# A change to a kernel

A Trainium2 kernel in raw Bass. Each change is traced through the code before it is run; then its result is given, and at the end why.

## The inputs

From the reference program:

~~~python
D_MODEL = 1024
BATCH = 1
SEQ = 256
DEPTH = 1
N_META = 16
BLOCK = 128
LEAD_PAD = BLOCK - N_META
SB_HEAD_DIM = 64
SB_WIDTH = D_MODEL // 2
SB_HEADS = SB_WIDTH // SB_HEAD_DIM
HG_HEAD_DIM = 128
HG_WIDTH = D_MODEL - SB_WIDTH
HG_HEADS = HG_WIDTH // HG_HEAD_DIM
MIX_WIDTH = SB_WIDTH + HG_WIDTH
IN_SPLITS = [SB_WIDTH, SB_WIDTH, SB_WIDTH, HG_WIDTH, HG_WIDTH, HG_WIDTH, HG_WIDTH]
IN_PROJ_WIDTH = sum(IN_SPLITS)
N_GROUPS = 4
EXPERTS_PER_GROUP = 8
N_EXPERTS = N_GROUPS * EXPERTS_PER_GROUP
TOP_K_IN_GROUP = 2
EXPERT_FF = D_MODEL // 2
MOE_BLOCK = 128
EPS = 1e-6
DEPTH_2 = 2
N_MEM = 256
HEAD_DIM = 64
MAIN_W = 3 * D_MODEL // 4
N_HEADS = MAIN_W // HEAD_DIM
MEM_HEADS = 4
MEM_W = D_MODEL - MAIN_W
MEM_HEAD_DIM = MEM_W // MEM_HEADS
MIX_W = MAIN_W + MEM_W
NSA_KV_HEADS = 1
NSA_KV_W = NSA_KV_HEADS * HEAD_DIM
CMP_LEN = 32
CMP_STRIDE = 16
CMP_HIDDEN = 4 * HEAD_DIM
SLC_BLOCK = 64
SLC_TOPK = 16
WINDOW = 512
NSA_Q_CHUNK = 64
FORCE_SCORE = 1.0e4
MOBA_BLOCK = 256
def setup_inputs(seed=0):
    out = dict(first_inputs(seed))
    for name, value in second_inputs(seed + 1).items():
        if name != "x":
            out[name + "_2"] = value
    return out
def setup_inputs(seed=0):
    import zlib
    import numpy as np
    out = dict(_drawn_inputs(seed))
    spreads = {}
    factors = {'hg_gain': 3.282,
     'g_ffn': 2.777,
     'b_router_group': 7.214,
     'b_router_expert': 6.059,
     'g_final': 2.701,
     'a_cmp_pe_k_2': 8.0,
     'a_cmp_w1_k_2': 3.085,
     'a_cmp_w2_k_2': 3.262,
     'a_cmp_pe_v_2': 6.098,
     'a_w_mem_kv_2': 2.828,
     'b_w_mem_kv_2': 2.88,
     'ffn_conv_b_2': 8.0}
    for name, (base, spread) in spreads.items():
        noise = np.random.default_rng([zlib.crc32(name.encode()), seed]).standard_normal(out[name].shape)
        drawn = base * np.exp(spread * noise) if base else spread * noise
        out[name] = jnp.asarray(drawn.astype(out[name].dtype))
    for name, factor in factors.items():
        out[name] = (out[name] * factor).astype(out[name].dtype)
    return out
~~~

## The kernel

This version passes the check below. Parts that the changes do not touch are left out, as marked.

~~~python
from contextlib import ExitStack
import concourse.bass as bass
import numpy as np
from concourse import mybir
F32 = mybir.dt.float32
BF16 = mybir.dt.bfloat16
U8 = mybir.dt.uint8
I32 = mybir.dt.int32
ALU = mybir.AluOpType
ACT = mybir.ActivationFunctionType
AX = mybir.AxisListType
P = 128
T = 256
TB = T // P
D = 1024
KT = D // P
META = 16
S1 = META + T
UNIT = 4096
RING = 6
HALF = 512
# ... lines 22 to 24 left out
EXPERTS = GROUPS * PER_GROUP
# ... lines 26 to 28 left out
MEM = 256
MEM_PAIRS = 2
SCALE = HD ** -0.5
CMP_LEN, CMP_STRIDE, CMP_HID = 32, 16, 256
N_CMP = (T - CMP_LEN) // CMP_STRIDE + 1
CMP_PAD = 16
BUCKETS, MAX_DIST = 32, 128
D_FF = 2816
# ... lines 37 to 44 left out
DUOS = EXPERTS // 2
# ... lines 46 to 48 left out
LAST_QUAD = DUOS // 2 - 2
SPARES = 4
# ... lines 51 to 54 left out
ARENA = 17340
DMA_SCRATCH = 8192
SCRATCH = 5
LOGITS = 8
# ... lines 59 to 69 left out
def bucket_table():
    def rows(dist):
# ... lines 72 to 81 left out
def ring_units():
    order = [("w_in", c) for c in (4, 3, 0, 1, 2)] + [("scratch", 0), ("w_in", 5), ("w_in", 6), ("w_out", 0), ("w_out", 1)]
# ... lines 84 to 91 stand in the diff
    start = len(order)
# ... lines 93 to 97 left out
    for i, key in enumerate(late):
# ... lines 99 to 103 left out
class Jobs:
    def __init__(self, banks):
        self.jobs, self.at, self.banks = [], {}, banks
    def add(self, name, engine, n):
        self.at[name] = len(self.jobs)
        self.jobs += [engine] * n
    def add_part(self, name, i, engine):
        self.at[name, i] = len(self.jobs)
        self.jobs.append(engine)
    def number(self, name, i=0):
        return self.at[name, i] if (name, i) in self.at else self.at[name] + i
    def bank(self, name, i=0):
        return self.number(name, i) % self.banks
# ... lines 117 to 124 left out
def beside(i):
    return {0: [("hgi", 0)], 2: [("hgi", 1)], 4: [("hgi", 2)], 5: [("hgis", 0)], 6: [("s0", 0), ("s1", 0), ("hgg", 0)], 7: [("ohg", 0)],
            9: [("hgg", 1)], 10: [("ohg", 1)]}.get(i, [])
# ... lines 128 to 141 stand in the diff
    return [("b_qm", 0), ("b_k", 0), ("step", 0), ("b_q", 0), ("step", 1), ("b_v", 0), ("step", 2), ("b_v", 1), ("step", 3), ("step", 4),
# ... lines 143 to 145 left out
def plan_jobs():
# ... lines 147 to 151 left out
    for what, i in first_block_order():
# ... lines 153 to 161 left out
        for what, part in beside(i):
            j.add_part(what, part, emptier(what, part))
    for what, part in last_rows():
        j.add_part(what, part, emptier(what, part))
    def add_normed(name):
        for tb in range(TB):
            j.add_part(name, 2 * tb, "A")
            if tb == 0:
# ... lines 170 to 179 stand in the diff
            for part in range(2):
                j.add_part(what, part, "V" if what == "cmp_l" else "A")
        elif what not in ("step", "summed", "last"):
# ... lines 183 to 186 left out
    for what, i in second_attention():
# ... lines 188 to 192 left out
def attention_units():
    units = []
    for layer in range(2):
# ... lines 196 to 202 left out
        memory = [(layer, "mem", pair, tb, 2 * pair) for pair in range(MEM_PAIRS) for tb in range(TB)]
        units += memory + main
    return units
def build(nc, x, meta_tokens, lb_logits, g_mix, w_in, sb_gain, hg_gain, w_out, g_ffn, w_router_group,
# ... lines 207 to 211 left out
    units, first_unit = ring_units()
    jobs = plan_jobs()
    att = attention_units()
    with ExitStack() as ctx:
        def sb(name, shape, dt=F32):
            return ctx.enter_context(nc.sbuf_tensor(name, shape, dt))
        def sem(name):
            return ctx.enter_context(nc.semaphore(name))
        bank = [ctx.enter_context(nc.psum_tensor(f"bank{i}", [P, HALF], F32)) for i in range(8)]
        ring = sb("ring", [P, RING, UNIT])
        X = sb("X", [P, TB, D])
        R = sb("R", [P, TB, D])
        wide_rows = sb("wide_rows", [P, KT * S1 + 2 * D])
        XT = wide_rows[:, 0:KT * S1].rearrange("p (k t) -> p k t", t=S1)
        rowvec = wide_rows[:, KT * S1:].rearrange("p (a d) -> p a d", d=D)
        arena_and_mem = sb("arena", [P, ARENA + UNIT // 2])
        arena = arena_and_mem[:, 0:ARENA]
        mem_kv = arena_and_mem[:, ARENA:].rearrange("p (a b c) -> p a b c", b=2, c=MEM)
        km, vm = [mem_kv[:, i] for i in range(2)], [mem_kv[:, 2 + i] for i in range(2)]
        ident = sb("ident", [P, P])
# ... lines 232 to 237 left out
        tri = sb("tri", [P, P])
# ... lines 239 to 242 left out
        w_router = sb("w_router", [P, KT, 36])
# ... lines 244 to 284 left out
        scratch = ring[:, SCRATCH, :]
        sbq = scratch[:, 0:4 * T].rearrange("p (a b) -> p a b", b=T)
        sbmask = scratch[:, 4 * T:4 * T + 2 * S1].rearrange("p (a b) -> p a b", b=S1)
# ... lines 288 to 296 stand in the diff
        dist_sb = arena[0:BUCKETS + 1, at_hgi:at_hgi + DIST_REV + DIST_FWD]
# ... lines 298 to 340 left out
        h_sums = [mem_kv[:, i].rearrange("p a b -> p (a b)").rearrange("p (s t) -> p s t", t=P) for i in (0, 2)] + [
            ab[2].rearrange("p (s t) -> p s t", t=P)]
# ... lines 343 to 353 stand in the diff
        squared, squares_read = sem("squared"), sem("squares_read")
# ... lines 355 to 361 left out
        job_done = sem("job_done")
# ... lines 363 to 374 left out
        moe = {k: sem(f"moe_{k}") for k in ("picks", "gathered", "taken", "gate_up", "silu", "hidden", "turned",
                                            "turned_copied", "down", "row", "extra_known", "gated", "combined")}
# ... lines 377 to 387 left out
        ln_done, normed = sem("ln_done"), sem("normed")
# ... lines 389 to 398 left out
        half_unit = UNIT // 2
# ... lines 400 to 404 left out
        x_half = X[:, :, :].rearrange("p b d -> p (b d)")
        w_at = {}
# ... lines 407 to 413 stand in the diff
            return 32 if units[n][0][:-1] == "ffn_in" else 16
        def use_count(n):
            return sum(arrivals(m) for m in range(n % RING, n + 1, RING))
        emptied = {"A": emptied_a, "V": emptied_v}
        def to_fill(pe, name, i=0):
            n = jobs.number(name, i)
            if n >= jobs.banks:
                engine, count = jobs.emptied(n - jobs.banks)
                pe.wait_ge(emptied[engine], count)
            return bank[n % jobs.banks]
        def filled(engine, name, i=0):
# ... lines 425 to 427 left out
        def wait_emptied(engine, name, i=0):
            who, count = jobs.emptied(jobs.number(name, i))
            engine.wait_ge(emptied[who], count)
        def wait_weights(pe, key):
            n = w_at[key]
            pe.wait_ge(landed[n % RING], use_count(n))
            return ring[:, n % RING, :]
# ... lines 435 to 447 left out
        for u, key in enumerate(att):
# ... lines 449 to 486 left out
        def weights_landed(engine, layer, what, j):
            n = ffn_at(layer, what, j)
            engine.wait_ge(landed[n % RING], use_count(n))
        head_parts = ((SB_HEADS, SB_D, 30), (HG_HEADS, P, 38))
        block = ctx.enter_context(nc.Block())
        @block.sync
# ... lines 493 to 500 stand in the diff
                "cmp_k": lambda c: kmaj(a_cmp_w1_k_2[0]),
                "cmp_v": lambda c: kmaj(a_cmp_w1_v_2[0]),
                "a_out": lambda c: kmaj(a_w_out_2[0, :, c * HALF:(c + 1) * HALF]),
                "kv": lambda c: kmaj(shared_w_kv_2[:, c * HALF:(c + 1) * HALF]),
                "b_in": lambda c: kmaj(b_w_in_2[0, :, c * HALF:(c + 1) * HALF]),
                "b_out": lambda c: kmaj(b_w_out_2[0, :, c * HALF:(c + 1) * HALF]),
# ... lines 507 to 513 stand in the diff
                last_job["w_in", c] = job
            for c, job in ((0, ("a_q", 1)), (1, ("a_kv", 1)), (2, ("a_v", 0))):
                last_job["a_in", c] = job
            for c, job in ((0, ("b_k", 1)), (1, ("b_k", 2)), (2, ("b_v", 3))):
                last_job["kv", c] = job
            for c, job in ((0, ("b_q", 1)), (1, ("b_q", 2))):
                last_job["b_in", c] = job
            for c in range(2):
                for w in ("a_out", "b_out"):
                    last_job[w, c] = (w, 2 + c)
            def wait_read(n):
# ... lines 525 to 532 stand in the diff
                    sp.wait_ge(job_done, jobs.number(*last_job[what, c]) + 1)
                elif what == "moe":
                    sp.wait_ge(moe["down" if c >= 4 else "gate_up"], 2 * (DUOS - 1 if c < SPARES else DUOS))
# ... lines 536 to 543 left out
            def load(n):
                what, c = units[n]
                if arrivals(n) == 0:
# ... lines 547 to 555 stand in the diff
                    for h in range(2):
                        sp.dma_start(dst[:, :, h, :], w[:, :, h, c * 256:(c + 1) * 256]).then_inc(landed[n % RING], 16)
                    return
                elif what[:-1] == "ffn_out":
                    rows = slice(c * 4 * P, min((c + 1) * 4 * P, D_FF))
                    src = kmaj(ffn_w_out_2[int(what[-1]), rows, :])
                    dst = slot(n, src.shape[1], src.shape[2])
                elif what == "moe":
                    name, half = FIRST_DUO[c]
                    dst = ring[:, n % RING, :].rearrange("p (r m) -> p r m", r=2)
                    src = experts[name][0].rearrange("e (p k) n -> p e (k n)", p=P)[:, 0:2, half * half_unit:(half + 1) * half_unit]
                else:
                    src = simple[what](c)
                    dst = slot(n, src.shape[1], src.shape[2])
                sp.dma_start(dst, src).then_inc(landed[n % RING], 16)
# ... lines 571 to 576 left out
            def next_unit(u, pair, spared):
                dst, arrived = place_of(u, spared)
                src = expert(u, pair)
                sp.dma_start(dst if isinstance(pair, int) else dst.rearrange("p (e m) -> p e m", e=1), src).then_inc(arrived, 16)
            def used_up(u, pairs):
                sp.wait_ge(moe["down" if u >= 4 else "gate_up"], pairs * 2)
# ... lines 583 to 605 left out
            base = first_unit["moe"]
# ... lines 607 to 618 left out
            sp.wait_ge(job_done, jobs.number("router", 1) + 1)
# ... lines 620 to 622 left out
            sp.dma_start(x_half, expert(4, 1, slice(0, half_unit))).then_inc(x_in, 16)
# ... lines 624 to 627 left out
            for u, (name, half) in enumerate(FIRST_DUO[:SPARES]):
                sp.wait_ge(moe["down" if name == "down" else "gate_up"], half + 1)
                next_unit(u, 2, False)
# ... lines 631 to 645 stand in the diff
            even_pair(LAST_QUAD, range(SPARES))
            sp.wait_ge(moe["extra_known"], 1)
            more = sp.value_load(extra[0:1, 0:1], min_val=0, max_val=PASSES - 1)
            with sp.If(more > 0):
                for u in range(6):
                    n = base + u
                    sp.wait_ge(landed[n % RING], use_count(n) - (0 if u < SPARES else 32))
                with sp.Fori(0, more) as p:
                    with sp.Fori(0, DUOS) as i:
                        sp.wait_ge(ov["done"], p * DUOS + i + 1)
# ... lines 656 to 658 left out
                sp.wait_ge(ov["done"], more * DUOS + 1)
                for u in range(6):
                    sp.dma_start(ring[:, (base + u) % RING, :], expert(u, DUOS - 2 if u < SPARES else DUOS - 3)).then_inc(ov_back, 16)
            even_pair(LAST_QUAD, range(SPARES, 6))
            for units_of, pairs, upper_in in (((0, 1, 2, 3), DUOS - 2, last_upper_in), ((4, 5), DUOS - 1, last_down_in)):
                for half in range(2):
                    for u in units_of:
                        used_up(u, pairs)
# ... lines 667 to 673 stand in the diff
            for i, (tb, cut) in enumerate(((0, slice(0, D)), (1, slice(0, HALF)), (1, slice(HALF, D)))):
                sp.wait_ge(ln_done, 8 + i)
                sp.dma_start(out[0, tb * P:(tb + 1) * P, cut], X[:, tb, cut]).then_inc(stored, 16)
            sp.wait_ge(stored, 16 * 3)
        @block.tensor
        def _(pe):
            def transposes(name, i, pairs):
                out_bank = to_fill(pe, name, i)
                for (rows, at, n), src in pairs:
                    last = pe.transpose(out_bank[0:rows, at:at + n], src, ident[0:n, 0:n])
                last.then_inc(job_done, 1)
            def product(dst, pairs):
                for k, (lhsT, rhs) in enumerate(pairs):
                    last = pe.matmul(dst, lhsT, rhs, start=k == 0, stop=k == len(pairs) - 1)
                return last
            def keep_awake(n, at):
                for _ in range(n):
                    pe.matmul(bank[at][:, :], zeros[:, 0:P], zeros[:, :], start=True, stop=True)
# ... lines 692 to 695 left out
            def turn_block(name, tb, ahead):
# ... lines 697 to 714 stand in the diff
                for r in range(2):
# ... lines 716 to 735 left out
            def distances(i):
                at, n = ((0, DIST_REV), (DIST_REV, DIST_FWD))[i]
                pe.wait_ge(dist_ready, 1)
# ... lines 739 to 760 stand in the diff
                w = w_in_unit(c)
                b = to_fill(pe, name, i)
                for r in range(1 if wide else 2):
                    m, n, src = (i, S1, slice(0, S1)) if wide else (2 * i + r, T, slice(META, S1))
                    last = product(b[:, r * T:r * T + n], [(w[:, k, m * P:(m + 1) * P], XT[:, k, src]) for k in range(KT)])
                last.then_inc(job_done, 1)
            def rows_job(name, i, c):
                w = w_in_unit(c)
                b = to_fill(pe, name, i)
                if i < 2:
                    at = META + i * P
                    product(b[:, :], [(XT[:, k, at:at + P], w[:, k, :]) for k in range(KT)]).then_inc(job_done, 1)
# ... lines 773 to 1070 left out
            def moe_down(e, i, first=False):
                for half in range(2):
# ... lines 1073 to 1078 left out
                    else:
                        arrived(e, "down", half, i)
                        w = of_pair(e or "first", "down", half)
                    outputs(e, half, w).then_inc(moe["down"], 1)
# ... lines 1083 to 1095 stand in the diff
                moe_gate_up(2, 1, i)
                moe_turn(2, i)
                moe_down(2, i)
# ... lines 1099 to 1104 left out
            moe_turn(0, 0)
# ... lines 1106 to 1112 stand in the diff
            more = pe.value_load(extra[0:1, 0:1], min_val=0, max_val=PASSES - 1)
            with pe.If(more > 0):
                with pe.Fori(0, more) as p:
                    with pe.Fori(0, DUOS // 2) as i:
                        pe.wait_ge(ov["picks"], p + 1)
                        pe.wait_ge(ov["done"], p * DUOS + i * 2 + 1)
                        gather(i, ov["gathered"]).then_inc(ov["gathered"], 1)
                        pe.wait_ge(ov["taken"], p * (DUOS // 2) + i + 1)
                        for r in range(2):
                            pe.wait_ge(ov["loaded"], p * (96 * DUOS) + i * 192 + 96 * (r + 1))
# ... lines 1123 to 1125 left out
                            pe.wait_ge(ov["gated"], p * (DUOS // 2) + i + 1)
# ... lines 1127 to 1136 left out
                pe.wait_ge(ov["taken"], more * (DUOS // 2) + 1)
                pe.wait_ge(ov["gated"], more * (DUOS // 2) + 1)
# ... lines 1139 to 1148 left out
            keep_awake(2, 0)
            moe_down(e, 0)
# ... lines 1151 to 1159 stand in the diff
                    _, kind, pair, tb, h = att[u]
# ... lines 1161 to 1171 left out
                def scores(together):
# ... lines 1173 to 1178 stand in the diff
                    before = together[0] - 1
# ... lines 1180 to 1204 left out
                def value_parts(u, seg):
# ... lines 1206 to 1209 left out
                    pairs = []
# ... lines 1211 to 1228 left out
                def values(together):
                    kind = att[together[0]][1]
                    if kind == "moba":
                        wait_emptied(pe, "b_v", 1 if att[together[0]][2] < 2 else 3)
# ... lines 1233 to 1240 stand in the diff
                        if first:
                            pe.wait_ge(at_oc, g)
                    if kind == "nsa":
                        sides = []
                        for u in together:
                            dst, pairs = value_parts(u, 0)
# ... lines 1247 to 1253 left out
                def step(i):
# ... lines 1255 to 1260 left out
                        trans(older[-1])
# ... lines 1262 to 1268 stand in the diff
                if c not in wa:
                    wa[c] = wait_weights(pe, ("a_in", c))[:, 0:KT * (A_CUTS[c + 1] - A_CUTS[c])].rearrange("p (k n) -> p k n", k=KT)
                return lambda k: wa[c][:, k, at - A_CUTS[c]:at - A_CUTS[c] + n]
# ... lines 1272 to 1276 left out
            def tiles(name, job, w_of_tiles):
                b = to_fill(pe, name, job)
# ... lines 1279 to 1289 stand in the diff
                    twice(b, T, a_cols(1024 if i else 832, 64)).then_inc(job_done, 1)
# ... lines 1291 to 1295 left out
            def compressed(what):
                if what == "cmp_h":
                    pe.wait_ge(cmp_in, 1)
                    wc = [wait_weights(pe, (key, 0)).rearrange("p (j n) -> p j n", n=CMP_HID) for key in ("cmp_k", "cmp_v")]
# ... lines 1300 to 1305 left out
                elif what == "cmp_hT":
                    wait_emptied(pe, "cmp_h")
                    for kv in range(2):
                        b = to_fill(pe, "cmp_hT", kv)
                        rows = slice(32 * kv, 32 * kv + N_CMP)
# ... lines 1311 to 1351 left out
            for what, i in first_attention():
# ... lines 1353 to 1357 left out
                elif what == "last":
                    for job in range(4):
# ... lines 1360 to 1368 stand in the diff
                def up_sums(u, i, at, weights, columns):
# ... lines 1370 to 1377 left out
                def summed(rows, i):
                    return lambda k: rows[:, i, k * P:(k + 1) * P]
                def first_columns(u, j):
                    weights_landed(pe, layer, "in", u // 2)
                    up_sums(u, j, 0, as_loaded(u, 0, j), turned(j, 0))
                def up(u):
# ... lines 1384 to 1406 left out
                    up_sums(u, 1, 1, summed(s, 3), turned(1, 1)).then_inc(ph["tile"], 1)
                def down(p, which):
# ... lines 1409 to 1414 left out
                def pair_summed(p):
                    if p < 2:
                        pe.wait_ge(ph["h_sums"], p + 1)
# ... lines 1418 to 1445 stand in the diff
                    if p % 2 == 0:
                        weights_landed(pe, layer, "out", p // 2)
                    pe.wait_ge(ph["hidden"], 2 * p + 2)
                    if p == 0:
                        pe.wait_ge(ph["summed"], FFT - 3)
# ... lines 1451 to 1453 left out
                        pe.wait_ge(ph["summed"], FFT - 1)
# ... lines 1455 to 1551 left out
        def _(act):
            step = chained(act, act_step)
            def empty(name, i, *moves):
                b = filled(act, name, i)
                for dst, src, func in moves:
                    last = act.activation(dst, src(b), func)
                last.then_inc(emptied_a, 1)
# ... lines 1559 to 1701 left out
            mixed_squares(1, 1)
# ... lines 1703 to 1711 stand in the diff
            def empty_normed(name, gain, bias, k_norm=None):
                if k_norm is not None:
                    norm_root(k_norm, 0)
                for tb in range(TB):
                    for j in range(2 - tb):
                        b = filled(act, name, 2 * tb + j)
                        for r in range(4):
                            k = 4 * j + r
                            dst, src = XT[:, k, tb * P:(tb + 1) * P], b[:, r * P:(r + 1) * P]
                            if bias is None:
                                last = act.activation(dst, src, ACT.Copy, scale=gain[:, k:k + 1])
                            else:
                                last = act.activation(dst, src, ACT.Identity, scale=cols[:, gain + k:gain + k + 1],
                                                      bias=cols[:, bias + k:bias + k + 1])
# ... lines 1726 to 1733 stand in the diff
# ... lines 1734 to 1743 left out
            def moe_turned(e, i, first=False):
                act.wait_ge(moe["turned"], i * 2 + (e + 1))
# ... lines 1746 to 1760 stand in the diff
# ... lines 1761 to 1769 left out
            moe_quad(LAST_QUAD)
# ... lines 1771 to 1778 stand in the diff
                for n, signal in ((0, y_squared), (1, sq_ready)):
                    act.activation(R[:, tb, n * HALF:(n + 1) * HALF], bank[4 + 2 * tb + n][:, :], ACT.Square,
                                   accum_out=sm(604 + 2 * tb + n, 1)).then_inc(signal, 1)
# ... lines 1782 to 1789 stand in the diff
            empty_normed("xTa", cols[:, PACK["g_final"][0]:PACK["g_final"][0] + KT], None)
# ... lines 1791 to 1812 left out
            def first_other(what, i):
# ... lines 1814 to 1847 left out
                elif what == "a_qm":
                    empty("a_qm", 0, (qmT[:, :, :], pair, ACT.Copy))
# ... lines 1850 to 1857 stand in the diff
# ... lines 1858 to 1860 left out
            def ffn(layer):
# ... lines 1862 to 1864 left out
                def keep_first(u):
                    act.wait_ge(ph["tile"], u + 1)
                    if u >= 2:
                        act.wait_ge(ph["summed"], u - 1)
# ... lines 1869 to 2227 left out
            def moe_quad(i, first=False, rows_taken=False):
                if not rows_taken:
                    moe_row(0, i, first)
                moe_hidden(1, i, first)
                moe_taken(1, i)
                moe_gated(1, i)
                moe_row(1, i, first)
                moe_hidden(2, i)
# ... lines 2236 to 2425 left out
                def add(tb, n):
                    b = filled(dve, name, 2 * tb + n)
                    if (name, tb, n) == ("b_out", 1, 1):
                        dve.wait_ge(last_out, 1)
                    v = X[:, tb, n * HALF:(n + 1) * HALF]
                    count_emptied(stt(v, v, ALPHA, b[:, :], ALU.mult, ALU.add))
                    emptied_self()
                return add
            def add_y(name):
                first = phase_sems[name]["first"]
# ... lines 2436 to 2440 left out
                def add(tb, n):
                    if (tb, n) == (0, 0):
                        dve.wait_ge(phase_sems[name]["kept"], FFT + 1)
                        stt(rows(0, 0), rows(0, 0), ALPHA, product(1), ALU.mult, ALU.add)
                        dve.wait_ge(first, 2)
                        step(tt(u2, u2, product(6), ALU.add))
                        stt(rows(0, 1), rows(0, 1), ALPHA, u2, ALU.mult, ALU.add)
                        step(stt(both, both, ALPHA, halves(u2), ALU.mult, ALU.add))
                        dve.wait_ge(first, 3)
                        tt(rows(0, 1), rows(0, 1), product(5), ALU.add)
                        tt(rows(1, 1), rows(1, 1), product(5), ALU.add)
                        dve.wait_ge(first, 4)
                        step(tt(rows(0, 0), rows(0, 0), product(2), ALU.add))
                    elif (tb, n) == (0, 1):
                        dve.wait_ge(first, 5)
                        step(tt(rows(0, 1), rows(0, 1), product(3), ALU.add))
                    elif (tb, n) == (1, 1):
                        dve.wait_ge(first, 6)
                        step(tt(both, both, halves(product(7)), ALU.add))
                    else:
                        dve.wait_ge(first, 7)
                        step(tt(rows(1, 0), rows(1, 0), product(4), ALU.add))
# ... lines 2463 to 2543 left out
        def _(pool):
# ... lines 2545 to 2591 left out
            def gated_norm(tb):
                wait_emptied(pool, "ohg", tb)
                rows = R[:, tb, HALF:2 * HALF]
# ... lines 2595 to 2599 left out
                pool.tensor_tensor(rows, rows, hgg[:, tb, :], ALU.mult).then_inc(gated_normed, 1)
# ... lines 2601 to 2605 left out
            pool.wait_ge(job_done, jobs.number("mT1", 1) + 1)
# ... lines 2607 to 2610 left out
            def load_rowvec(*vectors):
# ... lines 2612 to 2617 stand in the diff
            for t in (pc, vz, hidT):
# ... lines 2619 to 2701 left out
~~~

## The check

Each version is built for the chip and then run in the instruction-level simulator with its race detector on. The run must end, and the outputs must be finite and agree with the reference within bounds. A version can fail by a data race, a semaphore race, a deadlock, NaN or inf, wrong values, a read of memory that it has not written, or a refusal by the build. The simulator fills memory that was never written with NaN and refuses most reads of bytes that still belong to an earlier tile.

## Change 1, to the kernel above

~~~diff
--- before.py
+++ after.py
@@ -84,8 +84,8 @@
     first = {"moe": len(order)}
     order += [("moe", u) for u in range(len(DUO_UNITS))]
     first["second"] = len(order)
-    order += [("mem", 0), ("mem_kv_a", 0), ("a_in", 0), ("a_in", 1), ("a_in", 2), ("cmp_k", 0)]
-    order += [("mem", 1), ("a_out", 0), ("cmp_v", 0), ("mem_kv_b", 0), ("a_out", 1)]
+    order += [("a_in", 0), ("a_in", 1), ("a_in", 2), ("cmp_k", 0), ("cmp_v", 0), ("free", 5)]
+    order += [("a_out", 0), ("free", 1), ("free", 2), ("a_out", 1), ("free", 4)]
     def ffn(layer):
         first[f"ffn{layer}"] = len(order)
         order.extend([(f"ffn_in{layer}", j) for j in range(STEPS_F)] + [(f"ffn_out{layer}", j) for j in range((STEPS_F + 1) // 2)])
@@ -128,14 +128,12 @@
 def last_rows():
     return [("mT0", 0), ("mT0", 1), ("w_out0", 0), ("mT1", 0), ("mT1", 1), ("w_out0", 1), ("x2T0", 0), ("w_out1", 0), ("x2T0", 1),
             ("w_out1", 1), ("x2T1", 0), ("x2T1", 1), ("router", 0), ("router", 1), ("cbT", 0)]
-def between(name, tb):
-    return {("xTa", 0): [("mem_a", 0)], ("xTa", 1): [("mem_a", 1)], ("xTf0", 0): [("mem_b", 2)], ("xTf0", 1): [("mem_b", 3)]}.get((name, tb), [])
 def emptier(what, i):
     return "V" if what in ("s1", "w_out0", "w_out1", "router") or (what, i) == ("x2T1", 1) else "A"
 def first_attention():
-    return [("a_q", 0), ("a_kv", 0), ("a_q", 1), ("a_q", 2), ("a_kv", 1), ("cmp_h", 0), ("a_qm", 0), ("cmp_hT", 0), ("step", 0),
-            ("a_v", 0), ("cmp_kv", 0), ("step", 1), ("mem_a", 2), ("cmp_l", 0), ("mem_a", 3), ("step", 2), ("mem_b", 0), ("step", 3),
-            ("step", 4), ("mem_b", 1), ("step", 5), ("cmp_pT", 0), ("step", 6), ("summed", 6), ("step", 7), ("step", 8), ("summed", 7),
+    return [("a_qm", 0), ("a_kv", 0), ("step", 0), ("a_q", 0), ("step", 1), ("cmp_h", 0), ("step", 2), ("a_q", 1), ("cmp_hT", 0),
+            ("step", 3), ("a_v", 0), ("cmp_kv", 0), ("a_q", 2), ("cmp_l", 0), ("a_kv", 1), ("step", 4), ("step", 5), ("cmp_pT", 0),
+            ("step", 6), ("summed", 6), ("step", 7), ("step", 8), ("summed", 7),
             ("step", 9), ("step", 10), ("summed", 0), ("step", 11), ("step", 12), ("summed", 1), ("step", 13), ("step", 14), ("step", 15),
             ("summed", 2), ("step", 16), ("step", 17), ("summed", 3), ("step", 18), ("step", 19), ("last", 0)]
 def second_attention():
@@ -170,10 +168,7 @@
                 j.add_part(name, 1, "A")
             else:
                 j.add(name + "_last", "V", 1)
-            for what, part in between(name, tb):
-                j.add_part(what, part, "A")
     j.add("pos", "V", 1)
-    j.add("memT", "A", 4)
     add_normed("xTa")
     for what, i in first_attention():
         if what in ("cmp_hT", "cmp_l", "cmp_pT"):
@@ -288,9 +283,7 @@
         at_zm = 4 * T + 2 * S1
         zm = [scratch[:, at_zm + i * S1:at_zm + (i + 1) * S1] for i in range(3)]
         wTs = [scratch[:, at_zm + 3 * S1 + i * 3 * P:at_zm + 3 * S1 + (i + 1) * 3 * P] for i in range(2)]
-        mem_slot = [n for n, key in enumerate(units) if key == ("mem", 0)][0] % RING
-        mem_rows = ring[:, mem_slot, 0:TB * D].rearrange("p (b d) -> p b d", d=D)
-        memT = ring[:, mem_slot, TB * D:TB * D + KT * MEM].rearrange("p (k t) -> p k t", t=MEM)
+        memT = [X[:, k % 2, k // 2 * MEM:(k // 2 + 1) * MEM] for k in range(KT)]
         vflat = rowvec[:, :, :].rearrange("p a b -> p (a b)")
         sbv = vflat[:, 0:3 * HALF].rearrange("p (a b) -> p a b", b=HALF)
         kT_rows = vflat[:, 3 * HALF:4 * HALF]
@@ -343,11 +336,16 @@
         by_dist = nc.dram_tensor("by_dist", [HEADS, DIST_REV + DIST_FWD], F32).ap()
         by_token = nc.dram_tensor("by_token", [HEADS, P, T], F32).ap()
         by_block = nc.dram_tensor("by_block", [HEADS, CMP_PAD, T], F32).ap()
+        by_memory = nc.dram_tensor("by_memory", [P, UNIT // 2], F32).ap()
+        mem_stage = [(0, MEM, w_router[:, :, :].rearrange("p k n -> p (k n)")[:, 0:MEM]), (MEM, P, tri[:, :]),
+                     (MEM + P, P, wide_rows[:, 0:P])]
         expanded = sem("expanded")
         spare_in = [sem(f"spare_in{i}") for i in range(SPARES)]
         last_upper_in, last_down_in = sem("last_upper_in"), sem("last_down_in")
         landed = [sem(f"landed{i}") for i in range(RING)]
-        in_x, in_mem, in_small, in_dist = sem("in_x"), sem("in_mem"), sem("in_small"), sem("in_dist")
+        in_x, in_small, in_dist = sem("in_x"), sem("in_small"), sem("in_dist")
+        mem_in, mem_weights_in, mem_turned, mem_kept = sem("mem_in"), sem("mem_weights_in"), sem("mem_turned"), sem("mem_kept")
+        mem_made, mem_staged, mem_stored, mem_back = sem("mem_made"), sem("mem_staged"), sem("mem_stored"), sem("mem_back")
         in_pack, in_pack1 = sem("in_pack"), sem("in_pack1")
         head_ms, head_root = sem("head_ms"), sem("head_root")
         gated_normed, stick_rows = sem("gated_normed"), sem("stick_rows")
@@ -407,7 +405,7 @@
         for n, key in enumerate(units):
             w_at[key] = n
         def arrivals(n):
-            if units[n] == ("mem", 1) or units[n][0] in ("scratch", "none"):
+            if units[n][0] in ("scratch", "none", "free"):
                 return 0
             if units[n][0] == "moe":
                 return 16 * (DUOS // 2 if units[n][1] < SPARES else DUOS)
@@ -493,8 +491,6 @@
         def _(sp):
             kmaj = lambda w: w.rearrange("(k p) n -> p k n", p=P)
             simple = {
-                "mem_kv_a": lambda c: kmaj(a_w_mem_kv_2[0]),
-                "mem_kv_b": lambda c: kmaj(b_w_mem_kv_2[0]),
                 "w_in": lambda c: kmaj(w_in[0, :, c * HALF:(c + 1) * HALF]),
                 "w_out": lambda c: kmaj(w_out[0, :, c * HALF:(c + 1) * HALF]),
                 "a_in": lambda c: kmaj(a_w_in_2[0, :, A_CUTS[c]:A_CUTS[c + 1]]),
@@ -507,7 +503,7 @@
             }
             def slot(n, a, b):
                 return ring[:, n % RING, 0:a * b].rearrange("p (a b) -> p a b", b=b)
-            last_job = {("mem_kv_a", 0): ("mem_a", 3), ("mem_kv_b", 0): ("mem_b", 3), ("mem", 1): ("mem_b", 3),
+            last_job = {("free", 1): ("a_kv", 1), ("free", 2): ("a_v", 0), ("free", 4): ("cmp_h", 0),
                         ("w_out", 0): ("w_out1", 0), ("w_out", 1): ("w_out1", 1), ("cmp_k", 0): ("cmp_h", 0), ("cmp_v", 0): ("cmp_h", 0)}
             for c, job in ((4, ("hgf", 3)), (3, ("hgq", 1)), (5, ("hgi", 2)), (6, ("hgg", 1)), (0, ("sbq", 1)),
                            (1, ("sbk", 3)), (2, ("sbv", 2))):
@@ -525,8 +521,8 @@
                 what, c = units[n]
                 if what == "scratch":
                     sp.wait_ge(wT_used, 2 * SB_HEADS)
-                elif (what, c) == ("mem", 0):
-                    return
+                elif (what, c) == ("free", 5):
+                    sp.wait_ge(moe["down"], 2 * DUOS)
                 elif (what, c) == ("b_out", 1):
                     sp.wait_ge(last_out, 1)
                 elif (what, c) in last_job:
@@ -547,9 +543,6 @@
                     return
                 if n >= RING:
                     wait_read(n - RING)
-                if what == "mem":
-                    sp.dma_start(mem_rows, mem_2[0].rearrange("(b p) d -> p b d", p=P)).then_inc(landed[n % RING], 16)
-                    return
                 if what[:-1] == "ffn_in":
                     w = ffn_w_in_2[int(what[-1])].rearrange("(k p) (h n) -> p k h n", p=P, h=2)
                     dst = ring[:, n % RING, :].rearrange("p (k h n) -> p k h n", h=2, n=256)
@@ -631,15 +624,27 @@
             for u in range(SPARES, 6):
                 used_up(u, 2)
                 next_unit(u, 2, False)
-            def odd_pair(i):
+            sp.dma_start(X[:, :, :], mem_2[0].rearrange("(b p) d -> p b d", p=P)).then_inc(mem_in, 16)
+            def mem_weights(layer, i):
+                used_up(0, i * 2 + 1)
+                src = kmaj((a_w_mem_kv_2, b_w_mem_kv_2)[layer][0])
+                sp.dma_start(slot(base, src.shape[1], src.shape[2]), src).then_inc(mem_weights_in, 16)
+            def odd_pair(i, memory=None):
                 for u in range(6):
+                    if u == SPARES and memory is not None:
+                        mem_weights(memory, i)
                     used_up(u, i * 2 + (0 if u < SPARES else 1))
                     next_unit(u, i * 2 + 1, u < SPARES)
             def even_pair(i, of=range(6)):
                 for u in of:
                     used_up(u, i * 2 + (1 if u < SPARES else 2))
                     next_unit(u, i * 2 + 2, False)
-            with sp.Fori(1, LAST_QUAD) as i:
+            for layer in range(2):
+                odd_pair(1 + layer, memory=layer)
+                even_pair(1 + layer, (1, 2, 3))
+                sp.wait_ge(mem_made, 2 * layer + 2)
+                even_pair(1 + layer, (0, 4, 5))
+            with sp.Fori(3, LAST_QUAD) as i:
                 odd_pair(i)
                 even_pair(i)
             odd_pair(LAST_QUAD)
@@ -667,7 +672,12 @@
                         dst, arrived = place_of(u, u < SPARES)
                         sp.dma_start(dst[:, part_of(half)], expert(u, DUOS - 1, part_of(half))).then_inc(upper_in if half else arrived, 16)
             second = first_unit["second"]
-            for u in (0, 1, 2, 3, 4, 5, 8, 9, 10, 7):
+            for u in (2, 1, 0):
+                load(second + u)
+            used_up(1, DUOS)
+            sp.wait_ge(mem_stored, 16 * 3 * 4)
+            sp.dma_start(arena_and_mem[:, ARENA:ARENA + half_unit], by_memory).then_inc(mem_back, 16)
+            for u in (3, 4, 6, 9):
                 load(second + u)
             for key in first_unit["late"]:
                 load(w_at[key])
@@ -697,18 +707,6 @@
                 pe.wait_ge(normed, ahead + tb + 1)
                 for j in range(2):
                     transposes(*((name + "_last", 0) if (tb, j) == (1, 1) else (name, 2 * tb + j)), [((P, r * P, P), X[:, tb, (4 * j + r) * P:(4 * j + r + 1) * P]) for r in range(4)])
-            def normed_to_cols(name, ahead, rows=X, ready=normed, awake=(0, 0, 0), at=(5, 5, 5)):
-                for tb in range(TB):
-                    keep_awake(awake[tb], at[tb])
-                    pe.wait_ge(ready, ahead + tb + 1)
-                    for j in range(2):
-                        transposes(*((name + "_last", 0) if (tb, j) == (1, 1) else (name, 2 * tb + j)), [((P, r * P, P), rows[:, tb, (4 * j + r) * P:(4 * j + r + 1) * P]) for r in range(4)])
-                    for what, part in between(name, tb):
-                        mem_product(what, part)
-                keep_awake(awake[2], at[2])
-                for j in range(3):
-                    wait_emptied(pe, name, j)
-                wait_emptied(pe, name + "_last")
             pe.wait_ge(pool_const, 3)
             pe.wait_ge(in_x, 32)
             for j in range(KT // 2):
@@ -739,22 +737,28 @@
                 pe.wait_ge(in_dist, 32)
                 b = to_fill(pe, "dist", i)
                 pe.matmul(b[0:HEADS, 0:n], dist_rel, dist_sb[:, at:at + n], start=True, stop=True).then_inc(job_done, 1)
-            def mem_columns(j):
-                if j == 0:
-                    pe.wait_ge(landed[mem_slot], use_count(w_at["mem", 0]))
-                transposes("memT", j, [((P, r * T + tb * P, P), mem_rows[:, tb, (2 * j + r) * P:(2 * j + r + 1) * P])
-                                       for r in range(2) for tb in range(TB)])
-            def mem_product(name, part):
-                if (name, part) == ("mem_a", 0):
-                    wait_emptied(pe, "memT", 3)
-                w = wait_weights(pe, ("mem_kv" + name[-2:], 0)).rearrange("p (k n) -> p k n", n=HALF)
-                b = to_fill(pe, name, part)
-                m = part % 2
-                if part < 2:
-                    pairs = [(w[:, k, m * P:(m + 1) * P], memT[:, k, :]) for k in range(KT)]
-                else:
-                    pairs = [(memT[:, k, m * P:(m + 1) * P], w[:, k, MEM:2 * MEM]) for k in range(KT)]
-                product(b[:, 0:MEM], pairs).then_inc(job_done, 1)
+            def mem_columns():
+                pe.wait_ge(mem_in, 16)
+                for j in range(4):
+                    if j >= 2:
+                        pe.wait_ge(mem_kept, j - 1)
+                    for r in range(2):
+                        for tb in range(TB):
+                            last = pe.transpose(bank[2 + j % 2][:, r * T + tb * P:r * T + (tb + 1) * P],
+                                                X[:, tb, (2 * j + r) * P:(2 * j + r + 1) * P], ident[:, :])
+                    last.then_inc(mem_turned, 1)
+            def mem_product(layer, side):
+                w = ring[:, base % RING, :].rearrange("p (k n) -> p k n", n=HALF)
+                if side == 0:
+                    pe.wait_ge(mem_weights_in, 16 * (layer + 1))
+                pe.wait_ge(moe["taken"], 2 * (layer + 2) + side + 1)
+                for m in range(2):
+                    if side == 0:
+                        pairs = [(w[:, k, m * P:(m + 1) * P], memT[k]) for k in range(KT)]
+                    else:
+                        pairs = [(memT[k][:, m * P:(m + 1) * P], w[:, k, MEM:2 * MEM]) for k in range(KT)]
+                    last = product(bank[2 + side][:, m * MEM:(m + 1) * MEM], pairs)
+                last.then_inc(mem_made, 1)
             def w_in_unit(c):
                 return wait_weights(pe, ("w_in", c)).rearrange("p (k n) -> p k n", n=HALF)
             def cols_job(name, i, c, wide):
@@ -1083,13 +1087,22 @@
             def moe_combine(e, i):
                 pe.wait_ge(moe["row"], i * 2 + (e + 1))
                 combine(e).then_inc(moe["combined"], 1)
-            def moe_quad(i, first=False, combined=False):
+            def moe_quad(i, first=False, combined=False, memory=None):
+                if memory == 0:
+                    mem_columns()
                 moe_gate_up(1, 0, i, first)
                 if not combined:
                     moe_combine(0, i)
                 moe_gate_up(1, 1, i)
+                if memory == 0:
+                    pe.wait_ge(mem_kept, 4)
+                elif memory == 1:
+                    pe.wait_ge(mem_staged, 2)
                 moe_gather(1, i)
                 moe_turn(1, i)
+                if memory is not None:
+                    for side in range(2):
+                        mem_product(memory, side)
                 moe_down(1, i, first)
                 moe_gate_up(2, 0, i)
                 moe_combine(1, i)
@@ -1106,7 +1119,10 @@
             moe_down(0, 0)
             pe.wait_ge(moe["picks"], 2)
             moe_quad(0, first=True)
-            with pe.Fori(1, LAST_QUAD) as i:
+            for layer in range(2):
+                moe_quad(1 + layer, memory=layer)
+            pe.wait_ge(mem_staged, 4)
+            with pe.Fori(3, LAST_QUAD) as i:
                 moe_quad(i)
             moe_combine(0, LAST_QUAD)
             pe.wait_ge(moe["extra_known"], 1)
@@ -1151,9 +1167,6 @@
             keep_awake(3, 0)
             pe.wait_ge(moe["row"], e + 1)
             combine(e, final=True)
-            for j in range(4):
-                mem_columns(j)
-            attention = [0]
             def attend(layer):
                 sets = sets_of(layer)
                 def score_parts(u):
@@ -1173,6 +1186,7 @@
                     _, kind, pair, _, _ = att[together[0]]
                     if kind == "mem":
                         wait_emptied(pe, "b_qm" if layer else "a_qm")
+                        pe.wait_ge(mem_back, 16)
                     else:
                         wait_emptied(pe, "b_q" if layer else "a_q", pair // 2)
                         wait_emptied(pe, *(("b_k", pair // 2) if layer else ("a_kv", 1)))
@@ -1233,8 +1247,6 @@
                     elif kind == "nsa":
                         for name, i in (("a_v", 0), ("cmp_kv", 0), ("cmp_pT", 0), ("cmp_pT", 1)):
                             wait_emptied(pe, name, i)
-                    elif layer == 0:
-                        wait_emptied(pe, "mem_a", 3)
                     pe.wait_ge(at_tc, together[-1] + 1)
                     for u in together:
                         g, first = group_of(u)
@@ -1262,7 +1274,9 @@
                     if i >= LATE + 1:
                         values(sets[i - LATE - 1])
                 return step
-            normed_to_cols("xTa", 0)
+            keep_awake(6, jobs.bank("xTa", 2))
+            for tb in range(TB):
+                turn_block("xTa", tb, 0)
             wa = {}
             def a_cols(at, n):
                 c = max(c for c in range(3) if A_CUTS[c] <= at)
@@ -1279,11 +1293,22 @@
                 for i, w_of in enumerate(w_of_tiles):
                     last = product(b[:, i * T:(i + 1) * T], [(w_of(k), XT[:, k, 0:T]) for k in range(KT)])
                 last.then_inc(job_done, 1)
+            def first_project_a(tb):
+                b = to_fill(pe, "a_qm") if tb == 0 else bank[jobs.bank("a_qm")]
+                for r in range(2):
+                    w = a_cols(1188 + r * P, P)
+                    for k in range(KT):
+                        if (tb, r) == (0, 0) and k % 4 == 0:
+                            wait_emptied(pe, "xTa", k // 4)
+                        last = pe.matmul(b[:, r * T + tb * P:r * T + (tb + 1) * P], w(k), XT[:, k, tb * P:(tb + 1) * P], start=k == 0, stop=k == KT - 1)
+                return last
+            first_project_a(0)
+            wait_emptied(pe, "xTa", 2)
+            wait_emptied(pe, "xTa_last")
+            first_project_a(1).then_inc(job_done, 1)
             def first_projections(what, i):
                 if what == "a_q":
                     tiles("a_q", i, [a_cols((2 * i + r) * P, P) for r in range(2)])
-                elif what == "a_qm":
-                    tiles("a_qm", 0, [a_cols(1188 + r * P, P) for r in range(2)])
                 elif what == "a_kv":
                     b = to_fill(pe, "a_kv", i)
                     twice(b, 0, a_cols(896 if i else 768, 64))
@@ -1360,9 +1385,7 @@
                         a_out_part(job, (4, 5)).then_inc(job_done, 1)
                 elif what[:3] == "cmp":
                     compressed(what)
-                elif what[:3] == "mem":
-                    mem_product(what, i)
-                else:
+                elif what != "a_qm":
                     first_projections(what, i)
             def ffn(layer, name, ahead):
                 ph = phase_sems[f"ffn{layer}"]
@@ -1418,28 +1441,23 @@
                         pe.wait_ge(ph["w_sums"], 4 * (FFT + p + 1))
                     else:
                         pe.wait_ge(ph["pair_sums"], SUM_ORDER.index(p) + 1)
-                early = 2 + layer
+                early, behind = (((0, 1), (0, 1)), ((2, 0), (3, 1), (2, 1), (3, 0))) if layer == 0 else (((0, 1, 2), (0, 1, 2)), ((3, 0), (3, 1)))
                 if layer == 0:
                     turn_block(name, 0, ahead)
-                for what, part in between(name, 0):
-                    mem_product(what, part)
                 for j in range(2):
                     wait_emptied(pe, name, j)
-                    for u in range(early):
+                    for u in early[j]:
                         first_columns(u, j)
                     if j == layer - 1:
                         turn_block(name, 1, ahead)
                 if layer == 0:
                     turn_block(name, 1, ahead)
-                for what, part in between(name, 1):
-                    mem_product(what, part)
+                    for u, j in behind[:2]:
+                        first_columns(u, j)
                 wait_emptied(pe, name, 2)
                 wait_emptied(pe, name + "_last")
-                for what, part in between(name, 1):
-                    wait_emptied(pe, what, part)
-                for u in range(early, 4):
-                    for j in range(2):
-                        first_columns(u, j)
+                for u, j in behind[2 - 2 * layer:]:
+                    first_columns(u, j)
                 for u in range(FFT):
                     up(u)
                 for p in range(LAST_PAIRS[0]):
@@ -1703,9 +1721,6 @@
             mixed_root(1)
             rows_scaled(1)
             other("cbT", 0)
-            def mem_kept(what, part):
-                dst = (km, vm)[part // 2][0 if what == "mem_a" else 1]
-                empty(what, part, (dst[:, part % 2, :], lambda b: b[:, 0:MEM], ACT.Copy))
             def norm_root(k, tb):
                 act.wait_ge(stat_ready, 5 + 2 * k + tb)
                 act.activation(sm(600 + tb, 1), sm(600 + tb, 1), ACT.Sqrt).then_inc(sq_ready, 1)
@@ -1726,8 +1741,6 @@
                         last.then_inc(emptied_a, 1)
                     if k_norm is not None and tb == 0:
                         norm_root(k_norm, 1)
-                    for what, part in between(name, tb):
-                        mem_kept(what, part)
             act.wait_ge(router_arg, 1)
             act.activation(sm(200, 8), sm(200, 8), ACT.Exp).then_inc(router_exp, 1)
             act.wait_ge(router_arg, 2)
@@ -1746,15 +1759,35 @@
                 if not first:
                     act.wait_ge(moe["combined"], i * 2 + (e - 1))
                 turned(e).then_inc(moe["turned_copied"], 1)
-            def moe_quad(i, first=False):
+            def mem_columns():
+                for j in range(4):
+                    act.wait_ge(mem_turned, j + 1)
+                    act.activation(X[:, :, j * MEM:(j + 1) * MEM], bank[2 + j % 2][:, :].rearrange("p (a t) -> p a t", t=T),
+                                   ACT.Copy).then_inc(mem_kept, 1)
+            def mem_out(n):
+                act.wait_ge(mem_made, n + 1)
+                if n:
+                    act.wait_ge(mem_stored, 16 * 3 * n)
+                for at, w, v in mem_stage:
+                    last = act.activation(v, bank[2 + n % 2][:, at:at + w], ACT.Copy)
+                last.then_inc(mem_staged, 1)
+            def moe_quad(i, first=False, memory=None):
+                if memory == 0:
+                    mem_columns()
                 moe_silu(1, i, first)
                 moe_turned(1, i, first)
+                if memory is not None:
+                    for side in range(2):
+                        mem_out(2 * memory + side)
                 moe_silu(2, i)
                 moe_turned(2, i)
             moe_silu(0, 0, first=True)
             moe_turned(0, 0, first=True)
             moe_quad(0, first=True)
-            with act.Fori(1, LAST_QUAD) as i:
+            for layer in range(2):
+                moe_quad(1 + layer, memory=layer)
+            act.wait_ge(mem_stored, 16 * 3 * 4)
+            with act.Fori(3, LAST_QUAD) as i:
                 moe_quad(i)
             act.wait_ge(moe["extra_known"], 1)
             more = act.value_load(extra[0:1, 0:1], min_val=0, max_val=PASSES - 1)
@@ -1771,8 +1804,6 @@
             e = DUOS - 1
             moe_silu(e, 0)
             moe_turned(e, 0)
-            def mem_turned(j):
-                empty("memT", j, (memT[:, 2 * j:2 * j + 2, :], lambda b: b[:, :].rearrange("p (a t) -> p a t", t=T), ACT.Copy))
             act.activation(sm(7, 1), sm(7, 1), ACT.Sqrt)
             for tb in range(TB):
                 act.wait_ge(sums_ready, tb + 1)
@@ -1782,8 +1813,6 @@
                 act.wait_ge(sq_ready, 4 + 2 * tb)
                 act.wait_ge(stat_ready, 3 + tb)
                 act.activation(sm(12 + tb, 1), sm(605 + 2 * tb, 1), ACT.Sqrt, scale=1.0 / D, bias=sm(10 + tb, 1)).then_inc(sq_ready, 1)
-            for j in range(4):
-                mem_turned(j)
             def empty_ln(name, layer, which):
                 at = PACK_ROWS + layer * LAYER_ROWS
                 empty_normed(name, at + LAYER_PACK[f"ln{which}_g"][0], at + LAYER_PACK[f"ln{which}_b"][0], 2 * layer + which - 1)
@@ -1850,8 +1879,6 @@
                 elif what == "cmp_pT":
                     for j, n in enumerate((2, 1)):
                         empty("cmp_pT", j, (pcT[:, 2 * j:2 * j + n, :], lambda b, n=n: b[:, 0:n * T].rearrange("p (a t) -> p a t", t=T), ACT.Copy))
-                else:
-                    mem_kept(what, i)
             step_0 = attend(0)
             for what, i in first_attention():
                 if what == "step":
@@ -2612,6 +2639,12 @@
                 for i, v in enumerate(vectors):
                     src = bass.AP(tensor=v.tensor, offset=v.offset, ap=[[0, P], [1, D]])
                     pool.dma_start(rowvec[:, i, :], src).then_inc(rowvec_in, 16)
+            for n in range(4):
+                layer, side = divmod(n, 2)
+                pool.wait_ge(mem_staged, n + 1)
+                for at, w, v in mem_stage:
+                    to = (2 * side + layer) * HALF + at
+                    pool.dma_start(by_memory[:, to:to + w], v).then_inc(mem_stored, 16)
             pool.wait_ge(moe["down"], 2 * DUOS)
             load_rowvec(g_final)
             pool.wait_ge(sums_ready, 2)
~~~

### Trace

1. Hunks in order.
- `ring_units`: the eleven second-part entries change; `mem*` out, `free` in.
- `between` removed; `first_attention` reordered; `plan_jobs` loses `memT` and the `mem_*` jobs.
- `memT` now views X. New DRAM `by_memory`, a `mem_stage` over `w_router`, `tri` and `wide_rows[:, 0:P]`, and eight semaphores.
- `arrivals`, `simple`, `last_job`, `wait_read`, `load`: mem entries out, free entries in.
- sp: `mem_2` into X, `mem_weights`, two unrolled quads, new second loads, the `mem_back` DMA.
- PE: `normed_to_cols` out; `mem_columns` and `mem_product` on banks 2 and 3 inside quads 1 and 2; `first_project_a`; FFN column order.
- ACT: `mem_columns`, `mem_out`, old copies out.
- Pool: twelve stores.

2. Is X free when `mem_2` lands? `x_half` held the lower half of unit 4, pair 1. The load follows `used_up(4, 2)` and `used_up(5, 2)`, which wait for `moe["down"]` 4, so both down products of pairs 0 and 1 are complete. PE waits `mem_in` 16, the full count of one DMA. Closed.

3. Is the in-place transpose right? For j, PE reads X columns 256j to 256j+255 in both blocks and writes bank 2+j%2 at `r*T + tb*P`. ACT waits `mem_turned` j+1 and writes `X[:, r, 256j:256j+256]`. `memT[k]`, k=2j+r, is that address. For j=2 PE waits `mem_kept` 1, so bank 2 has been read; for j=3 it waits 2. PE waits 4 before the gather. Each write follows the reads of its own columns. Closed.

4. Do banks 2 and 3 clash with the gather? Quad 1 waits `mem_kept` 4 before `moe_gather`. The products wait for `taken` 5 and 6 (layer 0), then 7 and 8, the order of one two-part gather per quad after an initial one. ACT reads under `mem_made` n+1. The next gather waits `mem_staged` 2, and the loop is preceded by `mem_staged` 4. Two product groups share a bank but run one after the other. By the Trainium skill's PSUM page, `first_mm` clears bits, not data, so m=1 does not harm the finished m=0. The lines fixing the banks of turn and down are left out; no printed line places them on 2 or 3.

5. Ring slot of unit 0. With ten entries before moe, base is 10, slot 4. At i=1, `used_up(0, 3)` waits `gate_up` 6: pairs 0, 1 and 2 have been read. The memory weights land, PE waits `mem_weights_in` 16. Units 1 to 3 then take pair 4. Unit 0 is refilled only after `mem_made` 2. At i=2 the numbers are `gate_up` 10, `mem_weights_in` 32, `mem_made` 4. The weights have a separate semaphore, so `landed` still receives only its 16 × (DUOS // 2). The loop resumes at 3, with no pair skipped.

6. Can this cycle block? sp issues pair 3's down units (4 and 5) before it waits for `mem_made`. PE makes the memory products before down of pair 3 and needs only taken gathers and weights already issued. ACT reaches `mem_out` after `moe_turned(1, i)`, and PE's turn comes before the products. `mem_out(1)` waits `mem_stored` 48, which Pool supplies after `mem_staged` 1. No ring of waits is found.

7. Staging. Widths 256+128+128 make 512; `w_router` has 8×36 = 288 columns, enough for 256. ACT rewrites the stage only at `mem_stored` 48n, and Pool issues group n only at `mem_staged` n+1, so no later DMA can fill that count. The DMA page's warning about two DMAs in flight on one semaphore is met, since every wait is for the sum of everything issued. The router has read its weights before MoE. Later uses of `tri` are left out. ACT waits 192 before the loop, so later XT writes are ordered after the stores.

8. Destination. `(2*side+layer)*HALF+at` gives km[0], km[1], vm[0], vm[1] at indices 0, 1, 2, 3, as `mem_kv` is laid out. sp waits `mem_stored` 192 before reading `by_memory`. `used_up(1, DUOS)` covers all gate/up readers of spare slots. PE waits `mem_back` 16 before memory scores; values follow scores on PE. The `h_sums` overlays use indices 0 and 2 only, after layer 0 attention. Closed.

9. Second ring sequence: 16 to 21 occupy slots 4, 5, 0, 1, 2, 3; 22 to 26 occupy 4, 5, 0, 1, 2. Load 22 waits unit 16, `a_q` 1; load 25 waits `cmp_h`. Free entries receive no load and add 0 to `use_count`.

10. Is the guard of `a_in` 2 stale? `a_kv` 1 reads column 1024. A unit holds at most 512 columns, so the third cut is at most 1024 and this read is in unit 18, slot 0. In the new order `a_kv` 1 comes after `a_v` 0, yet `("free", 2)` still names `a_v` 0. The next slot 0 load is unit 30. If late loads go by number, unit 29 first waits `("free", 1)`, which is `a_kv` 1, and unit 28 waits for `a_out`. sp runs in order, so 30 then comes after the last reader. The late list is left out; the suspicion closes only on that order.

11. Attention order. `a_qm` precedes step 0, whose units are memory ones (four come first). `a_kv` 1 and all `a_q` precede step 4. The place of `cmp_pT` before step 6 is kept. PE skips `a_qm` in the loop because `first_project_a` made that job, in its planned place after `xTa_last`. Block 0 waits `xTa` 0 and 1 at k=0 and 4; block 1 waits parts 2 and last. Complete groups follow each other in the bank.

12. `keep_awake(6, jobs.bank("xTa", 2))` writes before any wait. Could it hit banks 4 to 7, which ACT squares after the last combine? The old `memT` jobs stood at these four numbers and were written at the same point, so for the old version to be safe their banks were 0 to 3; `xTa` 2 takes one of these. `moe["row"]` was waited on before the final combine. The bank is free.

13. FFN order. From `xTa` at 0, fifteen job parts of attention, then four `a_out`, put `xTf0` at 23 to 26: with eight banks 7, 0, 1, 2. Deferring `(2, 1)` and `(3, 0)` past `wait_emptied(name, 2)` and last fits two tiles on banks 1 and 2. The mapping is left out. Every (u, j) of u<4 is still made once: four early, two, then two; for layer 1 six early and `behind[0:]` two.

14. Weighing. No certain fault appears. The riskiest new accesses are the memory products on banks 2 and 3 inside MoE, closed by `pe.wait_ge(moe["taken"], ...)` and the `mem_staged` waits. The next risk is the stale guard of step 10, covered by the `a_kv` 1 wait of unit 29. If something fails, a race in a hidden bank or slot is likeliest. The forecast is that the version passes.

Verdict before the run: it passes the check (chance of passing: 69 in 100).

### Result

The version failed with a data race.

~~~text
RaceCondition: Single-core race (core 0)
READ(ring) without proper synchronization with prior op WRITE(ring) that updates landed0 to 192, but this READ only waited on landed0 >= 176. The prior op is SDMA packets on HWDGE queue of SP (qSPDynamicHW) engines 0,1,2,3,4,5,6,7,8,9,10,11,12,13,14,15 (#147 on engine 0).
Prior Instruction I-380 :  SP DMACopy wait:S[job_done]>=110 out=[dt.float32@ring_set:[[24576, 128], [512, 8], [1, 256]]] in=[dt.float32@in_ffn_w_in_2_set+256:[[5632, 128], [720896, 8], [1, 256]]] queue=qSPDynamicHW mode=Copy oob_is_err=True cce_op=AluOpType.bypass single_packet=False ant_dge_precooked=True  update:S[landed0]+=16
Current Instruction I-2892 :  PE Matmult out=[dt.float32@bank2_set+256:[[512, 64], [1, 256]]] in=[dt.float32@wide_rows_set:[[4224, 128], [1, 256]], dt.float32@ring_set+64:[[24576, 128], [1, 64]]] start_tensor_calc=True stop_tensor_calc=False tile_size=(128, 64) tile_position=(0, 0) 
~~~

## Trying a fix

Step 10 suspected this guard: `("free", 2): ("a_v", 0)` is the likely `job_done` 110 before the `ffn_w_in_2` load into slot 0, while `a_kv` 1 is the matmul still reading `a_in` 2 at `landed0` 176. Loading order did not cover it; both stale guards need `a_kv` 1.

~~~diff
--- before.py
+++ after.py
@@ -504,10 +504,10 @@
             def slot(n, a, b):
                 return ring[:, n % RING, 0:a * b].rearrange("p (a b) -> p a b", b=b)
-            last_job = {("free", 1): ("a_kv", 1), ("free", 2): ("a_v", 0), ("free", 4): ("cmp_h", 0),
+            last_job = {("free", 1): ("a_kv", 1), ("free", 2): ("a_kv", 1), ("free", 4): ("cmp_h", 0),
                         ("w_out", 0): ("w_out1", 0), ("w_out", 1): ("w_out1", 1), ("cmp_k", 0): ("cmp_h", 0), ("cmp_v", 0): ("cmp_h", 0)}
             for c, job in ((4, ("hgf", 3)), (3, ("hgq", 1)), (5, ("hgi", 2)), (6, ("hgg", 1)), (0, ("sbq", 1)),
                            (1, ("sbk", 3)), (2, ("sbv", 2))):
                 last_job["w_in", c] = job
-            for c, job in ((0, ("a_q", 1)), (1, ("a_kv", 1)), (2, ("a_v", 0))):
+            for c, job in ((0, ("a_q", 1)), (1, ("a_kv", 1)), (2, ("a_kv", 1))):
                 last_job["a_in", c] = job
             for c, job in ((0, ("b_k", 1)), (1, ("b_k", 2)), (2, ("b_v", 3))):
~~~

The slot 0 load now waits for the job count of `a_kv` 1, which follows `a_v` 0 and every other printed reader of `a_in` 2. The loads needed by attention, `cmp_v` and `a_out`, are issued earlier, so the longer wait should close no cycle. The remaining risk is a second fault in the reordered FFN columns, whose bank mapping is left out. A pass is likely. Chance of passing: 82 in 100.

The patched version passed the check.

The passing run confirms that slot 0 needed the wait for `a_kv` 1, and that this longer wait closes no cycle; the patched version was not run on a chip. The patch cures the fault and keeps the change. It gives up the unsafe overlap of the load with that reader; as sp runs in order, the loads after this one wait for `a_kv` 1 too. "both stale guards" overstates the second edit: unit 24 loads nothing, so the `("a_in", 2)` entry most likely goes unread.

## Why change 1 failed

A ring slot may be refilled only after the last job that reads it; the rule comes from the code and the message. Before the change `a_kv` 1 preceded `a_v` 0, so the wait for `a_v` 0 covered both. The Trainium skill's page "Trainium Architecture — The Big Picture" calls concurrent access to the same memory without synchronisation a real hazard, so a chip can compute with FFN weights here (not run).

The trace in hindsight. Step 10 had the stale guard, the slot and the reader, then closed on "If late loads go by number", an order assumed without checking. The printed `for key in first_unit["late"]: load(w_at[key])` walks a separate list of keys, and the body of `for i, key in enumerate(late)` is left out. Nothing there promises that unit 29 waits before unit 30. The slot's own wait was visibly earlier than `a_kv` 1, and no other wait was shown to precede the load. Step 14 repeats the error where it calls the stale guard covered by unit 29's wait.

Step 13's banks "7, 0, 1, 2" are also wrong. `a_v` 0 is job 109, so `xTa` starts at job 98 and `xTf0` at 121; eight banks would give `xTf0` banks 1 to 4, and would put step 12's `xTa` 2, job 100, on bank 4. Seven banks put job 100 on bank 2; `xTf0` would then take banks 2 to 5. The bank 2 of the message, for `a_kv` 1, job 114, fits seven and eight alike and does not decide between them. The bank count is left out. The patched version passes with the same numbering.

To carry over. When a change reorders the jobs that read a ring unit, recompute the last reader behind every `last_job` entry for that slot, including entries of placeholder units. Do not let a wait made for another slot stand in for it unless the printed load order proves that it comes first.
